# A change to a kernel

A Trainium2 kernel in raw Bass. Each change is traced through the code before it is run; then its result is given, and at the end why.

## The inputs

From the reference program:

~~~python
D_MODEL = 1024
BATCH = 1
SEQ = 256
DEPTH = 2
HEAD_DIM = 64
HGRN_WIDTH = D_MODEL // 4
HGRN_HEADS = HGRN_WIDTH // HEAD_DIM
HGRN_KEY_DIM = HEAD_DIM
HGRN_VAL_DIM = HEAD_DIM
HGRN_KEY_WIDTH = HGRN_HEADS * HGRN_KEY_DIM
HGRN_CHUNK = 64
ATTN_WIDTH = 3 * D_MODEL // 8
ATTN_HEADS = ATTN_WIDTH // HEAD_DIM
DILATED_PAIRS = ((128, 1), (512, 4), (2048, 16))
ATTN_BLOCK = 128
NUM_BUCKETS = 32
MAX_DISTANCE = 2048
SSM_WIDTH = D_MODEL - HGRN_WIDTH - ATTN_WIDTH
SSM_HEADS = SSM_WIDTH // HEAD_DIM
SSM_GROUPS = 2
SSM_STATE = 128
SSM_CONV = 4
SSM_CHUNK = 64
SSM_CONV_CH = SSM_WIDTH + 2 * SSM_GROUPS * SSM_STATE
MIX_WIDTH = HGRN_WIDTH + ATTN_WIDTH + SSM_WIDTH
IN_SIZES = (HGRN_KEY_WIDTH, HGRN_KEY_WIDTH, HGRN_WIDTH, HGRN_WIDTH, ATTN_WIDTH, ATTN_WIDTH, ATTN_WIDTH, SSM_WIDTH, SSM_CONV_CH, SSM_HEADS)
IN_COLS = 2 * HGRN_KEY_WIDTH + 2 * HGRN_WIDTH + 3 * ATTN_WIDTH + SSM_WIDTH + SSM_CONV_CH + SSM_HEADS
PEER_HEADS = 8
PEER_NKEYS = 128
PEER_DKEY = 128
def setup_inputs(seed=0):
    out = dict(first_inputs(seed))
    for name, value in second_inputs(seed + 1).items():
        if name != "x":
            out[name + "_2"] = value
    return out
def setup_inputs(seed=0):
    import zlib
    import numpy as np
    out = dict(_drawn_inputs(seed))
    spreads = {}
    factors = {'hgrn_norm_w': 5.056,
     'q_norm_w': 8.0,
     'k_norm_w': 8.0,
     'rel_bias': 2.783,
     'ssm_d': 4.402,
     'ffn_norm_w': 8.0,
     'ret_gn_2': 8.0,
     'sg_ln_2': 8.0,
     'norm_xa_2': 8.0,
     'norm_mem_2': 8.0,
     'norm_ffn_2': 3.745,
     'final_norm_2': 2.852}
    for name, (base, spread) in spreads.items():
        noise = np.random.default_rng([zlib.crc32(name.encode()), seed]).standard_normal(out[name].shape)
        drawn = base * np.exp(spread * noise) if base else spread * noise
        out[name] = jnp.asarray(drawn.astype(out[name].dtype))
    for name, factor in factors.items():
        out[name] = (out[name] * factor).astype(out[name].dtype)
    return out
~~~

## The kernel

This version passes the check below. Parts that the changes do not touch are left out, as marked.

~~~python
from collections import defaultdict
from contextlib import ExitStack, contextmanager
import numpy as np
import concourse.bass as bass
from concourse import mybir
ALU = mybir.AluOpType
ACT = mybir.ActivationFunctionType
AX = mybir.AxisListType
# ... lines 9 to 14 stand in the diff
TT = T // P
KD = D // P
DEPTH = 2
EPS = 1e-6
NEG = -1e30
BIG = 3e38
HEAD = 64
HG_HEADS, AT_HEADS, SS_HEADS = 4, 6, 6
HG_W, AT_W, SS_W = HG_HEADS * HEAD, AT_HEADS * HEAD, SS_HEADS * HEAD
GROUPS = 2
CONV_CH = SS_W + 2 * GROUPS * 128
CONV_TILES = CONV_CH // P
IN1 = 4 * HG_W + 3 * AT_W + SS_W + CONV_CH + SS_HEADS
BUCKETS, MAX_DISTANCE = 32, 2048
REL = T + P - 1
# ... lines 30 to 36 left out
GROUP = 8
GROUPS_OF_TOKENS = T // GROUP
GATE_BANKS = (0, 2, 6)
FEW = GROUP // 2
SUMS = T // FEW
STAGES = 4
GATES = T * NKEYS // 2
HELD = BLOCKS // 2
# ... lines 45 to 49 left out
LATE_BY = [sum(QUARTER[2 * n + 1] <= 4 * i + 4 for n in range(GROUPS_OF_TOKENS)) for i in range(HELD - LEAD)]
LATE_BY[-1] = GROUPS_OF_TOKENS
# ... lines 52 to 72 left out
HI_SLOTS, RAW_SLOTS, CHUNK_SIZE = 4, 8, 1024
# ... lines 74 to 143 left out
N_SECOND_CONST = 4 * (T + P) + 2 * TT * 32 + P
N_PHASE_CONST = max(N_HYBRID_CONST, N_SECOND_CONST)
class Steps:
    def __init__(self, before=None):
# ... lines 148 to 153 left out
    def count(self, name=None, stream=None):
        counted = stream or self.own_name
        self.counts[counted] += 1
        if name:
            name = self.named(name)
            assert name not in self.steps.marks, name
            self.steps.marks[name] = (counted, [(loop, base[counted]) for loop, _, base in self.path],
                                      self.counts[counted])
        return self.steps.semaphores[counted], 16 if stream else 1
# ... lines 163 to 191 left out
        mine = {name: i for name, i, _ in self.path}
# ... lines 193 to 209 left out
    def at(self, name, back=0):
        if self.steps.known is None:
            return self.steps.semaphores["dma_start"], 1
        marks = self.steps.known.marks
        if self.named(name) in marks:
            return self.value(*marks[self.named(name)], back)
        last = [f"{name}@hybrid{DEPTH - 1}"]
        return self.value(*marks[next(k for k in (name, *last) if k in marks)], back)
    def mine(self, lag=0):
        loops = [(loop, base[self.own_name]) for loop, _, base in self.path]
        return self.value(self.own_name, loops, self.counts[self.own_name] - lag)
def constants():
# ... lines 222 to 245 left out
        at = 2 * (T + P) + REL + n * P
        hybrid[:, at:at + P] = (p // (2 * span) == t // (2 * span)) & (p // span % 2 == 0) & (t // span % 2 == 1)
    second = np.zeros((P, N_SECOND_CONST), np.float32)
    gamma = 1.0 - np.exp2(-5.0 - np.arange(RET_HEADS))
    for h in range(RET_HEADS):
        at = h * (T + P)
        full = np.where(s >= p, np.exp(np.log(gamma[h]) * np.maximum(s - p, 0)), 0) * 64 ** -0.5
        second[:, at:at + T] = full
        second[:, at + T:at + T + P] = full[:, :P]
    at = 4 * (T + P)
    inv = np.float32(10000.0) ** (-np.arange(32, dtype=np.float32) / np.float32(32))
    angle = (np.arange(T, dtype=np.float32)[:, None] * inv[None].astype(np.float32)).reshape(TT, P, 32)
    second[:, at:at + 64] = np.cos(angle).transpose(1, 0, 2).reshape(P, 64)
    second[:, at + 64:at + 128] = np.sin(angle).transpose(1, 0, 2).reshape(P, 64)
    second[:, at + 128:] = s[:, :P] >= p
    return {"common": common, "hybrid_const": hybrid, "second_const": second}
def build(nc, dram, out, steps):
    ctx = ExitStack()
    with ctx:
        def sb(name, shape, dt=F32):
            return ctx.enter_context(nc.sbuf_tensor(name, shape, dt))
        for name in ("vector", "scalar", "tensor", "pool", *(f"dma_w{n}" for n in range(RAW_SLOTS)), "dma_down0", "dma_down1", "dma_up0",
                     "dma_up1", "dma_start", "dma_const", "dma_params", "dma_bias_out", "dma_bias_in", "dma_out", "dma_spill", "dma_front0", "dma_front1", "dma_back", *(f"dma_late{n}" for n in range(STAGES))):
            steps.semaphores[name] = ctx.enter_context(nc.semaphore(name))
        X = sb("x_res", [P, TT, D])
        with nc.sbuf_tensor("h_t", [P, KD, T], F32) as HT:
            pass
        HT_LO = sb("h_t_lo", [P, KD, T], F32R)
        with nc.sbuf_tensor("ring_lo", [P, RAW_SLOTS, CHUNK_SIZE], F32R) as RAW_LO:
            pass
        RING = sb("ring", [P, 2, 4096])
        RAW = RING[:, :, :].rearrange("p a (b n) -> p (a b) n", n=CHUNK_SIZE)
        COMMON = sb("common_sb", [P, N_COMMON])
        with nc.sbuf_tensor("hot_second0", [P, GROUP, 2, P], F32R) as HOT2_EVEN:
            pass
        with nc.sbuf_tensor("h_t_expert", [P, KD, T], F32R) as HT_EXPERT:
            pass
        PHASE = sb("phase_sb", [P, max(N_PHASE_CONST, KD * T)])
        HPAR = sb("hybrid_params", [P, N_HYBRID])
        LB = sb("lower", [P, 16])
        STAT = sb("stat", [P, 128])
# ... lines 287 to 293 stand in the diff
        with ExitStack() as second:
            second.enter_context(nc.sbuf_tensor("before_ya", [P, 3 * 512], F32))
            YA_HI = second.enter_context(nc.sbuf_tensor("ya_hi", [P, 2, T], F32R))
        GELU = sb("gelu", [P, 2, 512])
        COEF_HI, COEF_LO = sb("coef_hi", [P, 2, 512], F32R), sb("coef_lo", [P, 2, 512], F32R)
# ... lines 299 to 307 stand in the diff
                return second.enter_context(nc.sbuf_tensor(name, shape, dt))
            BRANCH_LO = over("branch_lo", [P, KD, T])
            over("before_mem", [P, N_SPAR], F32)
            MT_HI, MT_LO = over("mt_hi", [P, KD, T]), over("mt_lo", [P, KD, T])
            over("before_w", [P, 2 * KD * T], F32)
            W_HI = over("w_hi", [P, HI_SLOTS, CHUNK_SIZE])
            FF_HI, FF_LO = over("ff_hi", [P, KF, T]), over("ff_lo", [P, KF, T])
            over("before_branch", [P, 4112], F32)
            BRANCH_HI = over("branch_hi", [P, 6, T])
        sb("arena_gates", [P, GATES])
        with nc.sbuf_tensor("held_lo", [P, HELD, 512], F32R) as HELD_LO:
# ... lines 319 to 330 stand in the diff
        IOTA, IOTA16 = COMMON[:, 2 * P:3 * P], COMMON[:, 3 * P:3 * P + 16]
        bias_rows = nc.dram_tensor("bias_rows", [AT_HEADS, REL], F32, kind="Internal").ap()
        bias_full = nc.dram_tensor("bias_full", [P, AT_HEADS * (T + P)], F32, kind="Internal").ap()
        late_gates = nc.dram_tensor("late_gates", [P, T * 64], F32, kind="Internal").ap()
        mem_next = nc.dram_tensor("mem_next", [P, KD * T], F32, kind="Internal").ap()
        def carve(start, *sizes):
            pieces = []
            for n in sizes:
                pieces.append(ARENA[:, start:start + n])
                start += n
            assert start <= 32768, start
            return pieces, start
        def split(ap, pattern, **sizes):
            return ap.rearrange(pattern, **sizes)
        (SCR_,), after_scr = carve(0, TT * D)
# ... lines 346 to 348 left out
        HQ, FS, KEY = (split(a, "p (c t) -> p c t", c=2) for a in (HQ, FS, KEY))
# ... lines 350 to 355 left out
        QKSQ, HEADS, HEADS_SQ = (ARENA[:, a:a + n] for a, n in ((QKSQ, 1536), (heads_at, 512), (heads_at + 512, 512)))
# ... lines 357 to 391 left out
        G = split(ARENA[:, 0:GATES], "p (t n) -> p t n", t=T)
# ... lines 393 to 395 left out
        FINAL = ARENA[:, after_scr + N_SPAR:after_scr + N_SPAR + D]
# ... lines 397 to 421 left out
        def weight_block(sp, blocks, tag, l, j):
# ... lines 423 to 425 left out
            for half in range(2):
# ... lines 427 to 430 left out
                ap = bass.AP(tensor=dram[name].tensor, offset=l * (D * cols) + (k0 + first) * P * cols + c0,
# ... lines 432 to 443 left out
        def split_block(sp, l, j, n):
# ... lines 445 to 449 left out
            ap = bass.AP(tensor=dram[name].tensor, offset=l * (D * cols) + k * n * P * cols + c0,
                         ap=[[cols, P], [P * cols, k], [1, w]])
            sp.e.dma_start(front_raw(j, n, RAW), ap).then_inc(*sp.count(f"h{j}c{n}_in", f"dma_w{slot}"))
        def front_high(a, *chunks):
            for j, n in chunks:
# ... lines 455 to 458 left out
                a.e.activation(front_hi(j, n), front_raw(j, n, RAW), ACT.Copy).then_inc(*a.count(f"h{j}c{n}_hi"))
# ... lines 460 to 485 left out
                        for i, (z, y) in enumerate(((x[0], hi), (x[0], lo), (x[1], hi))):
                            m = pe.e.matmul(PS[:, 2 * (j % 2) + t, 0:w], z[:, k * n + kc, o], y[:, kc, :],
                                            start=n == 0 and kc == 0 and i == 0, stop=n == last and kc == k - 1 and i == 2)
            m.then_inc(*pe.count(f"h{j}c{n}_mm"))
            if n == last:
                pe.mark(f"h{j}_mm")
        def peer_block(sp, which, b, slot, l, name=None):
            n = 2 * D
            if which == "down":
                ap = bass.AP(tensor=dram["peer_down"].tensor, offset=l * (NKEYS * NKEYS * D) + b * (2 * P * D),
                             ap=[[D, P], [P * D, 2], [1, D]])
                view = RING[:, slot, 0:n].rearrange("p (j n) -> p j n", j=2)
            else:
                ap = bass.AP(tensor=dram["peer_up"].tensor, offset=l * (NKEYS * NKEYS * D) + b * (2 * D),
# ... lines 500 to 515 stand in the diff
            return 4 + b % 2
        def act_of(b):
            return ARENA[:, GATES + 512 * b:GATES + 512 * (b + 1)]
        def out_slot(b, j):
            return (2 * SPLIT.index(b) + j) % OUT_SLOTS
        def out_slot_free(b, j):
            n = 2 * SPLIT.index(b) + j - OUT_SLOTS
            return f"out_mm{SPLIT[n // 2]}{n % 2}"
        def held_slot(b):
            return HELD_HI[:, SPLIT.index(b) % HELD_SLOTS, :]
        def up_raw(b, j):
            return RING[:, b % 2, (2 + j) * D:(3 + j) * D]
        def enter_add(v, s, t, half):
            v.e.wait_ge(*v.at(f"out_last{t}{half}@hybrid{s - 1}"))
            x = X[:, t, half * 512:(half + 1) * 512]
# ... lines 531 to 537 left out
        def enter_scaled(v, s, weight, t, half):
            v.e.wait_ge(*v.at(f"t{t}{half}@in{s}"))
            w = weight[:, 4 * half:4 * half + 4].unsqueeze(2).broadcast_to([P, 4, P])
# ... lines 541 to 543 left out
        def enter_high(a, s, half):
            for t in range(TT):
                o = (slice(None), slice(4 * half, 4 * half + 4), slice(t * P, (t + 1) * P))
                a.e.wait_ge(*a.at(f"m{t}{half}@in{s}"))
                a.e.activation(HT_HI[o], HT[o], ACT.Copy).then_inc(*a.count(f"h{t}{half}@in{s}"))
# ... lines 549 to 563 left out
        def root_rows(pe, s, diagonal):
            pe.e.wait_ge(*pe.at(f"diagonal@in{s}"))
            pe.e.matmul(PS[:, 4, 0:T], ONES.broadcast_to([P, P]), diagonal, start=True, stop=True) \
# ... lines 567 to 611 left out
        def hybrid_params(p, l):
            p.e.dma_start(HPAR[:, :], bass.AP(tensor=dram["hybrid_par"].tensor, offset=l * (P * N_HYBRID),
                                              ap=[[N_HYBRID, P], [1, N_HYBRID]])) \
                .then_inc(*p.count(None, "dma_params"))
            p.e.dma_start(KEYS[:, :], bass.AP(tensor=dram["sub_keys"].tensor, offset=l * (P * P),
                                              ap=[[P, P], [1, P]])).then_inc(*p.count(f"params@in{l}", "dma_params"))
        def hybrid_pool(p):
            for l in p.layers("hybrid", DEPTH):
# ... lines 620 to 622 left out
                if l == 0:
                    p.e.wait_ge(*p.at("bias_out"))
                    p.e.dma_start(HANK, bass.AP(tensor=bias_rows.tensor, offset=0,
# ... lines 626 to 643 left out
                else:
                    p.e.dma_start(KEYS[:, 0:KD], bass.AP(tensor=dram["second_par"].tensor, offset=SECOND_PARAMS["norm_mix"][0],
                                                         ap=[[N_SECOND, P], [1, KD]])) \
                        .then_inc(*p.count(f"params@in{DEPTH}", "dma_params"))
        def hybrid_scalar(a, l):
# ... lines 649 to 651 left out
            if l == 0:
                a.e.wait_ge(*a.at("bias_mm@in0"))
                a.e.activation(ONE[0:AT_HEADS, 0:REL], PS[0:AT_HEADS, 3, 0:REL], ACT.Copy).then_inc(*a.count("bias_sb@in0"))
# ... lines 655 to 674 left out
            for t in range(TT):
                a.e.activation(HV[:, t, :], PS[:, 2 + t, 0:HG_W], ACT.Copy, scale=STAT[:, 54 + t:55 + t]) \
# ... lines 677 to 688 left out
            if l == 0:
                a.e.wait_ge(*a.at("flip"))
                a.e.activation(BIAS1.rearrange("p (b h) s -> p b (h s)", b=3), PS[:, 4:7, :], ACT.Copy) \
# ... lines 692 to 695 left out
            a.e.activation(CROSS.rearrange("p (i n) -> p i n", i=2), PS[:, 6:8, 0:2 * P], ACT.Copy) \
# ... lines 697 to 700 left out
            a.e.activation(grams[0:CHUNK, :, :, CHUNK:P],
                           PS[0:CHUNK, 4:6, 0:T].rearrange("p i (n t) -> p i n t", t=CHUNK), ACT.Copy) \
# ... lines 703 to 705 left out
            def tokens_out(j):
                _, _, _, c0, w = HYBRID_BLOCKS[j]
                a.e.wait_ge(*a.at(f"h{j}_mm"))
                for t in range(TT):
                    a.e.activation(U[:, t, c0 - 768:c0 - 768 + w], PS[:, 2 * (j % 2) + t, 0:w], ACT.Copy,
# ... lines 711 to 722 left out
            for s in (0, 64):
                a.e.activation(grams[s:s + 32, :, :, s + 32:s + 64],
                               PS[s:s + 32, 6:8, :].rearrange("p i (n t) -> p i n t", t=P)[:, :, :, s + 32:s + 64],
                               ACT.Copy).then_inc(*a.count("merge32" if s else None))
# ... lines 727 to 741 left out
            a.e.activation(HEADS, PS[:, 4, :], ACT.Copy).then_inc(*a.count())
# ... lines 743 to 746 left out
            for c0, c1, w in ((0, 2, STAT[:, 57:58]), (2, 3, STAT[:, 57:58]), (3, 4, hpar("k_norm")), (4, 6, hpar("k_norm"))):
                a.e.activation(QKT[:, c0:c1, :].rearrange("p c t -> p (c t)"),
                               PS[:, 5 + c0 // 2, (c0 % 2) * T:(c0 % 2) * T + (c1 - c0) * T], ACT.Copy, scale=w) \
                    .then_inc(*a.count("qkt" if c1 == 6 else None))
            def taps(tiles, ready):
                a.e.wait_ge(*a.at(ready))
                for c in tiles:
                    a.e.activation(XC[:, c, :], XB[:, c, 0:T], ACT.Copy, scale=hpar("conv_w", c, c + 1)) \
# ... lines 755 to 773 left out
            for n in range(5):
                a.e.wait_ge(*a.at(f"pt{n}"))
                w = min(4, 18 - 4 * n) * P
                a.e.activation(PT.rearrange("p h k t -> p (h k t)")[:, n * 512:n * 512 + w], PS[:, PROB_BANKS[n], 0:w],
                               ACT.Copy).then_inc(*a.count(f"pt{n}_ev"))
# ... lines 779 to 807 left out
            for t in range(TT):
                a.e.wait_ge(*a.at(f"key_mm{t}"))
                for b in range(4):
                    to = SC[:, t, :, :].rearrange("p (h c) n -> p h c n", c=2)[:, 4 * (b % 2):4 * (b % 2) + 4, b // 2, :]
                    a.e.activation(to, PS[:, 4 - 4 * t + b, :].rearrange("p (h n) -> p h n", h=4), ACT.Copy) \
# ... lines 813 to 816 left out
            for b in range(LEAD):
                act_out(b)
                if b in (2, 8):
                    t = int(b == 8)
                    a.e.wait_ge(*a.at(f"key_numbers{t}"))
                    for c in range(2):
                        half = HALF_KEYS[:, c, :, :].rearrange("p (h k) i -> p h k i", h=PEER_HEADS)
                        a.e.activation(half, TOPF.rearrange("p (h c) k -> p h c k", c=2)[:, :, c, 0::2].unsqueeze(2).broadcast_to(
                            [P, PEER_HEADS, TOPK, TOPK // 2]), ACT.Copy).then_inc(*a.count(f"half_keys{t}" if c else None))
                if b == LEAD - 2:
                    a.e.wait_ge(*a.at("best_off"))
                    a.e.activation(BESTV, OFF, ACT.Exp).then_inc(*a.count("best_exp"))
            def hot_high(n):
                a.e.wait_ge(*a.at(f"mask{n}"))
                if n >= 2:
                    a.e.wait_ge(*a.at(f"sum{2 * n - 3}"))
                for j in range(GROUP):
                    at = n * GROUP + j
                    a.e.activation(HOT2[n % 2][:, j, 0, :], MASK[:, j, :], ACT.Copy,
                                   scale=PARTS[:, at, 0:1].bitcast(F32)) \
                        .then_inc(*a.count(f"hot_high{n}" if j == GROUP - 1 else None))
            def gates_high(s):
# ... lines 839 to 846 stand in the diff
                        act_out(b)
            for n in range(GROUPS_OF_TOKENS + 1):
                if n >= 2:
                    gates_high(2 * n - 3)
                    acts_out(2 * n - 3)
                if n < GROUPS_OF_TOKENS:
                    hot_high(n)
                if n:
                    gates_high(2 * n - 2)
                    acts_out(2 * n - 2)
            gates_high(SUMS - 1)
            for b in range(LEAD, HELD):
                if 4 * (b - LEAD) + 3 > QUARTER[SUMS - 2]:
                    act_out(b)
            def high(which, slot, name):
                to = DOWN_HI if which == "down" else UP_HI
                a.e.activation(to[:, slot, :], raw(which, slot), ACT.Copy).then_inc(*a.count(name))
            def up_high(b, j):
                a.e.wait_ge(*a.at(f"up_in{b}{j}" if b >= 2 else f"up_in{b}"))
                if SPLIT.index(b) < 2:
                    a.e.wait_ge(*a.at(f"sum{SUMS - 1}"))
                if 2 * SPLIT.index(b) + j >= OUT_SLOTS:
# ... lines 869 to 877 stand in the diff
                    if SPLIT.index(b + 1) >= HELD_SLOTS:
                        a.e.wait_ge(*a.at(f"out_mm{SPLIT[SPLIT.index(b + 1) - HELD_SLOTS]}1"))
                    a.e.activation(held_slot(b + 1), act_of(b + 1), ACT.Copy).then_inc(*a.count(f"held_hi{b + 1}"))
                    up_high(b + 1, 1)
                if b == HELD - 10:
                    a.e.activation(HT_EXPERT[:, :, :], HT[:, :, :], ACT.Copy).then_inc(*a.count("ht_hi"))
                if b in (HELD - 7, HELD - 4):
                    slot = int(b == HELD - 4)
                    a.e.wait_ge(*a.at("out_mm151"))
                    a.e.wait_ge(*a.at(f"down_in{HELD + slot}"))
                    high("down", slot, f"down_hi_first{slot}")
            a.e.wait_ge(*a.at("up_first0"))
            a.e.wait_ge(*a.at(f"out_mm{HELD - 5}1"))
            high("up", 0, "up_hi_first")
            def gelu(b, name):
                a.e.activation(GELU[:, b, :], PS[:, 4 + b, :], ACT.Gelu_apprx_tanh).then_inc(*a.count(name))
            def coef_high(b, name):
                a.e.activation(COEF_HI[:, b, :], GELU[:, b, :], ACT.Copy).then_inc(*a.count(name))
            a.e.wait_ge(*a.at("act_in_first"))
            with a.loop("peer", BLOCKS // 4 - 1):
# ... lines 898 to 901 left out
                high("down", 0, "down_hi0")
# ... lines 903 to 907 left out
                high("up", 1, "up_hi1")
# ... lines 909 to 912 left out
                high("down", 1, "down_hi1")
# ... lines 914 to 918 left out
                high("up", 0, "up_hi0")
# ... lines 920 to 927 left out
            high("up", 1, "up_hi_last")
# ... lines 929 to 933 left out
        def hybrid_tensor(pe, l):
# ... lines 935 to 1064 left out
            for h in range(SS_HEADS):
                m = pe.e.matmul(PS[:, 5 + h // 2, (h % 2) * T:(h % 2 + 1) * T],
                                IDENT[0:SS_HEADS, h:h + 1].broadcast_to([SS_HEADS, P]), DT[0:SS_HEADS, 4, :],
# ... lines 1068 to 1112 left out
            for j, n in QUERY_ORDER:
                if (j, n) == (10, 1):
                    query_turn(1)
                if (j, n) == (10, 2):
                    pe.e.wait_ge(*pe.at("n2_diagonal"))
                    pe.e.matmul(PS[:, 4, 0:T], ONES.broadcast_to([P, P]), DIAGONAL, start=True, stop=True) \
# ... lines 1119 to 1138 left out
            def sums(s):
# ... lines 1140 to 1143 left out
                if s >= 3:
                    pe.e.wait_ge(*pe.at(f"low{s - 3}"))
                for j in range(FEW):
                    k, at = s % 2 * FEW + j, j % 2 * T
                    m = pe.e.matmul(PS[:, bank + j // 2, at:at + T], HOT1[:, n % 2, k, :],
# ... lines 1149 to 1167 left out
            for t in range(TT):
                for c in range(3):
                    m = pe.e.transpose(PS[:, t, c * P:(c + 1) * P], HKR[:, t, c, :], IDENT)
                m.then_inc(*pe.count(f"hk_t{t}"))
            for n in range(4 * (HELD - LEAD)):
                act_quarter(LEAD + n // 4, n % 4)
                for s in range(SUMS):
                    if QUARTER[s] == n:
                        sums(s)
# ... lines 1177 to 1258 left out
        def lower_bounds(v):
# ... lines 1260 to 1265 left out
            v.e.tensor_tensor(off, off, LB[:, 0:2].unsqueeze(1).broadcast_to([P, DEPTH, 2]), ALU.mult) \
# ... lines 1267 to 1273 left out
        def hybrid_vector(v, l):
            def bc(ap, n):
                return ap.unsqueeze(2).broadcast_to([P, ap.shape[1], n])
# ... lines 1277 to 1316 left out
            rows = ROOT.unsqueeze(1).broadcast_to([P, 2, T])
# ... lines 1318 to 1332 left out
            late = FS.rearrange("p c t -> p (c t)").rearrange("p (n i) -> p n i", i=2)
            flat_q, flat_k = (a.rearrange("p c t -> p (c t)") for a in (HQ, KEY))
            v.e.tensor_tensor(w[:, :, 1], flat_q.rearrange("p (n i) -> p n i", i=2)[:, :, 1], late[:, :, 1], ALU.mult) \
# ... lines 1336 to 1345 left out
            def fall(span, to):
                n = T // span
                b = SUM.rearrange("p (n s) -> p n s", n=n)
                v.e.tensor_tensor(to, b, b[:, :, span - 1:span].broadcast_to([P, n, 2 * span]), ALU.subtract) \
                    .then_inc(*v.count(f"fall{span}"))
            v.e.tensor_tensor(W64.rearrange("p c n s -> p (c n) s"), chunks[0],
                              chunks[0][:, :, CHUNK - 1:CHUNK].broadcast_to([P, 8, CHUNK]), ALU.subtract) \
# ... lines 1353 to 1367 left out
            for n, k in ((0, 1), (3, 2)):
                v.e.tensor_tensor(W128[:, :, n, :], W64[:, :, n, :],
                                  rise[:, :, k, CHUNK - 1:CHUNK].broadcast_to([P, 2, CHUNK]), ALU.mult) \
# ... lines 1371 to 1384 left out
            for n, span in enumerate(MASKED + [0]):
# ... lines 1386 to 1391 left out
                v.e.copy_predicated(grams, mask.bitcast(U32).unsqueeze(1).broadcast_to([P, 8, P]),
# ... lines 1393 to 1395 left out
                if l == 0 and n == 1:
                    v.e.wait_ge(*v.at("bias_ev"))
                    v.e.tensor_tensor(BIAS0, BIAS1[:, :, P:T], PHASE[:, T:T + P].unsqueeze(1).broadcast_to([P, AT_HEADS, P]),
                                      ALU.add).then_inc(*v.count())
                if l == 0 and n == 3:
                    v.e.tensor_tensor(BIAS1, BIAS1, PHASE[:, 0:T].unsqueeze(1).broadcast_to([P, AT_HEADS, T]), ALU.add) \
# ... lines 1402 to 1508 left out
            for g in (1, 0):
# ... lines 1510 to 1512 left out
                v.e.tensor_tensor(d, d, PS[:, 4 + 3 * g, 0:T + P].unsqueeze(1).broadcast_to([P, 3, T + P]),
# ... lines 1514 to 1586 left out
                    .then_inc(*v.count("n2_diagonal" if t else None))
            front_low(v, (11, 1), (10, 2), (10, 3))
            v.e.wait_ge(*v.at("n2_rows"))
            v.e.tensor_copy(ROOT, PS[:, 4, 0:T]).then_inc(*v.count())
            front_low(v, (11, 2), (11, 3))
            v.e.wait_ge(*v.mine())
            v.e.tensor_tensor(HT[:, :, :], HT[:, :, :], ROOT.unsqueeze(1).broadcast_to([P, KD, T]), ALU.mult).then_inc(*v.count("ht"))
            for j in (10, 11):
                v.e.wait_ge(*v.at(f"h{j}_mm"))
                for b in range(2):
                    h = 4 * (j - 10) + 2 * b
                    v.e.tensor_tensor(PQ[:, h:h + 2, :], PS[:, 2 * (j % 2) + b, :].rearrange("p (h t) -> p h t", h=2), rows,
                                      ALU.mult).then_inc(*v.count(f"h{j}_ev" if b else None))
            for t in range(TT):
                top_keys(v, t)
# ... lines 1602 to 1624 stand in the diff
                v.e.wait_ge(*v.at(f"mask{n}"))
                v.e.tensor_tensor(HOT2[n % 2][:, :, 1, :], MASK[:, :, :], each(PARTS[:, at:at + GROUP, 1].bitcast(F32)),
                                  ALU.mult).then_inc(*v.count(f"hot_low{n}"))
            def fold(n, w):
                act = ARENA[:, GATES + 512 * n:GATES + 512 * (n + w)].rearrange("p (j t) -> p j t", t=T)
                v.e.wait_ge(*v.at(f"act_ev{n + w - 1}"))
                v.e.tensor_tensor(act, act, G[:, :, 2 * n:2 * (n + w)].rearrange("p t j -> p j t"), ALU.mult) \
                    .then_inc(*v.count(f"fold{n}"))
                for k in range(1, w):
                    v.mark(f"fold{n + k}")
            for n in range(GROUPS_OF_TOKENS):
                hot(n)
            for s in range(SUMS - 4, SUMS):
                gates_low(s)
            v.e.wait_ge(*v.mine())
# ... lines 1640 to 1646 left out
            def low(which, slot, name):
# ... lines 1648 to 1650 left out
            for b in range(HELD):
# ... lines 1652 to 1663 left out
                if b in (HELD - 7, HELD - 4):
                    slot = int(b == HELD - 4)
                    v.e.wait_ge(*v.at(f"down_hi_first{slot}"))
                    low("down", slot, f"down_lo_first{slot}")
            v.e.wait_ge(*v.at("up_hi_first"))
            low("up", 0, "up_lo_first")
            v.e.wait_ge(*v.at(f"late_in{len(BACK) - 1}"))
            def coef(b, n2, name):
                act = GELU[:, b, :].rearrange("p (j t) -> p j t", j=2)
                v.e.tensor_tensor(act, act, G[:, :, bass.ds(n2, 2)].rearrange("p t j -> p j t"), ALU.mult) \
# ... lines 1674 to 1677 left out
            with v.loop("peer", BLOCKS // 4 - 1) as i:
                for b in range(2):
# ... lines 1680 to 1684 left out
                    low("down", b, f"down_lo{b}")
                    v.e.wait_ge(*v.at(f"up_hi{1 - b}"))
                    low("up", 1 - b, f"up_lo{1 - b}")
            for b in range(2):
# ... lines 1689 to 1692 left out
                if b == 0:
                    v.e.wait_ge(*v.at("up_hi_last"))
                    low("up", 1, "up_lo_last")
# ... lines 1696 to 1703 left out
        def top_keys(v, t):
# ... lines 1705 to 1729 left out
            for at, i, n, w in REACH:
                v.e.tensor_tensor(CAND[:, :, at:at + n * w].rearrange("p h (a b) -> p h a b", a=n),
                                  pair[:, :, 0, i:i + n].unsqueeze(3).broadcast_to([P, PEER_HEADS, n, w]),
                                  pair[:, :, 1, 0:w].unsqueeze(2).broadcast_to([P, PEER_HEADS, n, w]), ALU.add) \
# ... lines 1734 to 1742 left out
            v.e.tensor_tensor(OFF[:, t, :].rearrange("p (h k) -> p h k", h=PEER_HEADS), BV,
                              BV[:, :, 0:1].broadcast_to([P, PEER_HEADS, TOPK]), ALU.subtract) \
# ... lines 1745 to 1773 left out
            for c in range(2):
                v.e.copy_predicated(
                    HALF_KEYS[:, c, :, :].rearrange("p (h k) i -> p h k i", h=PEER_HEADS),
                    CHOICE[:, 0, c, :].rearrange("p (h k) -> p h k", h=PEER_HEADS).unsqueeze(3).broadcast_to(
                        [P, PEER_HEADS, TOPK, TOPK // 2]),
                    topf[:, :, c, 1::2].unsqueeze(2).broadcast_to([P, PEER_HEADS, TOPK, TOPK // 2])).then_inc(*v.count())
            for n, w in ((1, 4), (2, 2)):
# ... lines 1781 to 1783 left out
                for c in range(2):
                    v.e.copy_predicated(HALF_KEYS[:, c, :, 0::step],
                                        CHOICE[:, n, c, :].unsqueeze(2).broadcast_to([P, P, w]),
# ... lines 1787 to 1792 left out
                v.e.copy_predicated(HKR[:, t, c, :], CHOICE[:, 3, c, :], HALF_KEYS[:, c, :, 4]).then_inc(*v.count())
        def choice_gates(v):
            v.e.wait_ge(*v.at("best_exp"))
            v.e.wait_ge(*v.mine())
            v.e.tensor_reduce(STAT[:, 0:16], BESTV.rearrange("p t (h k) -> p (t h) k", h=PEER_HEADS), AX.X, ALU.add) \
                .then_inc(*v.count())
            v.e.wait_ge(*v.mine())
            v.e.reciprocal(STAT[:, 16:32], STAT[:, 0:16]).then_inc(*v.count())
            v.e.wait_ge(*v.mine())
            for t in range(TT):
                v.e.tensor_tensor(HKR[:, t, 2, :].rearrange("p (h k) -> p h k", h=PEER_HEADS),
                                  BESTV[:, t, :].rearrange("p (h k) -> p h k", h=PEER_HEADS),
                                  STAT[:, 16 + 8 * t:24 + 8 * t].unsqueeze(2).broadcast_to([P, PEER_HEADS, TOPK]),
                                  ALU.mult).then_inc(*v.count("hkr" if t else None))
            for t in range(TT):
# ... lines 1808 to 1815 stand in the diff
            return ap.unsqueeze(2).broadcast_to([P, ap.shape[1], TOPK])
        def chunk_view(g, w, which):
            return which.rearrange("p (k w) -> p k w", w=w)
        def done(*key):
            return f"c{AT[key]}_mm"
        def load_chunk(sp, g):
            _, src, l, k0, k, c0, w = CHUNKS[g]
            if g >= RAW_SLOTS:
                sp.e.wait_ge(*sp.at(f"c{g - RAW_SLOTS}_mm"))
            cols = COLUMNS[src]
            ap = bass.AP(tensor=dram[src].tensor, offset=l * (ROWS.get(src, D) * cols) + k0 * P * cols + c0,
                         ap=[[cols, P], [P * cols, k], [1, w]])
            sp.e.dma_start(RAW[:, g % RAW_SLOTS, :].rearrange("p (k w) -> p k w", w=w), ap) \
                .then_inc(*sp.count(f"c{g}_in", f"dma_w{g % RAW_SLOTS}"))
        def split_scalar(a, g):
# ... lines 1831 to 1833 left out
            a.e.activation(W_HI[:, g % HI_SLOTS, :], RAW[:, g % RAW_SLOTS, :], ACT.Copy).then_inc(*a.count(f"c{g}_hi"))
# ... lines 1835 to 1853 left out
        def norm_high(a, tag, pieces=PIECES):
            for t, half in pieces:
                a.e.wait_ge(*a.at(f"{tag}_m{t}{half}"))
                a.e.activation(HT_HI[:, 4 * half:4 * half + 4, t * P:(t + 1) * P],
                               HT[:, 4 * half:4 * half + 4, t * P:(t + 1) * P], ACT.Copy) \
# ... lines 1859 to 1904 left out
        def scaled_piece(v, tag, banks, weight, t, half):
            v.e.wait_ge(*v.at(f"{tag}_t{t}{half}"))
            w = weight[:, 4 * half:4 * half + 4].unsqueeze(2).broadcast_to([P, 4, P])
# ... lines 1908 to 1910 left out
        def low_piece(v, tag, t, half, to=HT_LO):
# ... lines 1912 to 1915 left out
        def norm_low(v, tag, banks, weight, to=HT_LO):
# ... lines 1917 to 1945 left out
        def second_pool(p):
            def params(l, name):
                p.e.dma_start(SPAR[:, 0:N_SECOND],
                              bass.AP(tensor=dram["second_par"].tensor, offset=l * (P * N_SECOND),
# ... lines 1950 to 1957 left out
            for l in range(DEPTH):
                p.e.dma_start(MEMW[:, l * n:(l + 1) * n],
                              bass.AP(tensor=dram["second_par"].tensor, offset=l * (P * N_SECOND) + o,
# ... lines 1961 to 1970 left out
            p.e.dma_start(FINAL, bass.AP(tensor=dram["final_norm_2"].tensor, offset=0, ap=[[0, P], [1, D]])) \
                .then_inc(*p.count("final_in", "dma_params"))
        def second_scalar(a):
# ... lines 1974 to 1979 left out
            def out_of_bank(to, bank, name, func=ACT.Copy, scale=1.0):
# ... lines 1981 to 1991 left out
            def mem_high(l, ready):
                for t, half in PIECES:
                    o = (slice(None), slice(4 * half, 4 * half + 4), slice(t * P, (t + 1) * P))
                    a.e.wait_ge(*a.at(ready(t, half)))
                    a.e.activation(MT_HI[o], MT[o], ACT.Copy).then_inc(*a.count(f"mt{l}_h{t}{half}"))
            for l in range(DEPTH):
# ... lines 1998 to 2033 left out
                for j in MIXED:
# ... lines 2035 to 2046 left out
                    if j == 13:
                        a.e.wait_ge(*a.at(f"conv{l}"))
                        a.e.activation(YA_HI[:, :, :], YA, ACT.Copy).then_inc(*a.count(f"ya{l}_hi"))
                    if j == 14:
                        upto(l, "s", 13, 3)
                        for t in range(TT):
                            o = (slice(None), slice(0, 4), slice(t * P, (t + 1) * P))
                            a.e.wait_ge(*a.at(f"rr{l}_m{t}"))
                            a.e.activation(BRANCH_HI[o], RT[o], ACT.Copy).then_inc(*a.count(f"rr{l}_h{t}"))
                        for t in range(TT):
                            a.e.wait_ge(*a.at(f"yc{l}_t{t}"))
                            a.e.activation(BRANCH_HI[:, 4:6, t * P:(t + 1) * P],
                                           PS[:, 6 + t, 0:2 * P].rearrange("p (k n) -> p k n", k=2), ACT.Copy) \
                                .then_inc(*a.count(f"yc{l}_h{t}"))
                    to, c0, func = ((QKVG, 0, ACT.Copy) if j == 6 else (QKVG, 512, ACT.Copy) if j == 7 else
# ... lines 2062 to 2068 left out
                for half in range(2):
                    upto(l, *(("b", 1, 1), ("o", 1, 0))[half])
                    for t in range(TT):
                        a.e.wait_ge(*a.at(f"mg{l}_t{t}{half}"))
                        a.e.activation(HT_HI[:, 4 * half:4 * half + 4, t * P:(t + 1) * P],
                                       PS[:, MERGE_BANKS[half] + t, :].rearrange("p (k n) -> p k n", k=4), ACT.Copy) \
# ... lines 2075 to 2150 left out
                for n in range(D_FF // 256):
# ... lines 2152 to 2162 left out
                    a.e.activation(wide(FF_HI[:, 2 * n:2 * n + 2, :]), FF[:, n % 2, :], ACT.Copy) \
                        .then_inc(*a.count(f"ff_hi{l}{n}"))
                upto(l, "w", 1, KF // 2 - 1)
        def second_tensor(pe):
# ... lines 2167 to 2217 left out
            for l in range(DEPTH):
# ... lines 2219 to 2396 left out
                def ff_root():
                    wait("ff_diagonal")
                    pe.e.matmul(PS[:, 6, 0:T], ONES.broadcast_to([P, P]), FF_DIAGONAL, start=True, stop=True) \
# ... lines 2400 to 2435 left out
        def second_vector(v):
# ... lines 2437 to 2475 left out
            def mem_scaled(l, to, name):
                for t, half in PIECES:
                    v.e.wait_ge(*v.at(f"mem_t{t}{half}"))
                    w = MEMW[:, l * KD + 4 * half:l * KD + 4 * half + 4].unsqueeze(2).broadcast_to([P, 4, P])
# ... lines 2480 to 2488 left out
            for l in range(DEPTH):
                if l == 0:
# ... lines 2491 to 2520 left out
                    v.e.tensor_tensor(ABC[:, 0:2, :], PS[:, 0, :].rearrange("p (c t) -> p c t", c=2),
                                      SQUARE.unsqueeze(1).broadcast_to([P, 2, T]), ALU.mult).then_inc(*v.count("ax0_ev"))
# ... lines 2523 to 2547 left out
                if l == 0:
                    v.e.wait_ge(*v.at(done(0, "s", 2, 1)))
                    v.e.tensor_tensor(ABC[:, 2:4, :], PS[:, 2, :].rearrange("p (c t) -> p c t", c=2),
                                      ROOT.unsqueeze(1).broadcast_to([P, 2, T]), ALU.mult).then_inc(*v.count("ab0_ev"))
# ... lines 2552 to 2554 left out
                v.e.tensor_tensor(WSM, spar("sg_w").rearrange("p (g n) -> p g n", g=4),
                                  tri.unsqueeze(1).broadcast_to([P, 4, P]), ALU.mult).then_inc(*v.count())
# ... lines 2557 to 2566 left out
                C, S = ([w[:, t, :].unsqueeze(1).broadcast_to([P, 8, 32]) for t in range(TT)] for w in (cos, sin))
# ... lines 2568 to 2593 left out
                v.e.tensor_tensor(VN, VN, spar("sg_ln").unsqueeze(1).broadcast_to([P, TT, 256]), ALU.mult) \
# ... lines 2595 to 2614 left out
                for t in range(TT):
                    v.e.wait_ge(*v.at(f"rr{l}_t{t}"))
                    w = spar("ret_gn").unsqueeze(2).broadcast_to([P, 4, P])
# ... lines 2618 to 2669 left out
                def softmax(h, *key):
# ... lines 2671 to 2681 left out
                    v.e.tensor_tensor(SX[:, h, :, :], SX[:, h, :, :],
                                      STAT[:, 24 + c:26 + c].unsqueeze(2).broadcast_to([P, TT, T]), ALU.mult) \
# ... lines 2684 to 2723 left out
                for n in range(D_FF // 256):
                    if l:
# ... lines 2726 to 2728 left out
                        v.e.tensor_tensor(SILU[:, n % 2, :].rearrange("p (c t) -> p c t", c=2),
                                          PS[:, 2 * (n % 2), :].rearrange("p (c t) -> p c t", c=2),
                                          FF_ROOT.unsqueeze(1).broadcast_to([P, 2, T]), ALU.mult) \
# ... lines 2732 to 2755 left out
        def _(eng):
# ... lines 2757 to 2764 left out
            for l in sp.layers("hybrid", DEPTH):
                for j in range(len(HYBRID_BLOCKS)):
                    for n in range(4):
                        if (j, n) in FRONT:
                            split_block(sp, l, j, n)
                    if j == 1:
                        sp.e.wait_ge(*sp.at("bias_mm@in0"))
                        sp.e.wait_ge(*sp.at("hybrid_start"))
                        sp.e.dma_start(PHASE[:, 0:N_HYBRID_CONST], dram["hybrid_const"]) \
                            .then_inc(*sp.count("phase_in", "dma_const"))
                n = len(HYBRID_BLOCKS)
                for b in range(2):
                    sp.e.wait_ge(*sp.at(f"h{n - 2 + b}_mm"))
                    peer_block(sp, "down", b, b, l, f"down_in{b}")
                    peer_block(sp, "up", b, b, l, f"up_in{b}")
                for b in range(2, HELD + 2):
                    sp.e.wait_ge(*sp.at(f"act_mm{b - 2}"))
                    peer_block(sp, "down", b, b % 2, l, f"down_in{b}")
# ... lines 2783 to 2789 stand in the diff
                        sp.e.wait_ge(*sp.at(f"up_lo{b - 2}{j}" if b - 2 in SPLIT else f"out_mm{b - 2}{j}"))
                        ap = bass.AP(tensor=dram["peer_up"].tensor, offset=l * (NKEYS * NKEYS * D) + b * (2 * D) + j * D,
                                     ap=[[NKEYS * D, P], [1, D]])
                        sp.e.dma_start(up_raw(b, j), ap).then_inc(*sp.count(f"up_in{b}{j}", f"dma_w{2 + 2 * (b % 2) + j}"))
                    if b - 2 in BACK:
                        k, n = BACK[b - 2], GATES // len(BACK)
                        if k == 0:
                            sp.e.wait_ge(*sp.at(f"fold{HELD - 1}"))
                            for late in range(GROUPS_OF_TOKENS - STAGES, GROUPS_OF_TOKENS):
                                sp.e.wait_ge(*sp.at(f"late_out{late}"))
                        sp.e.dma_start(ARENA[:, k * n:(k + 1) * n], late_gates[:, k * n:(k + 1) * n]) \
                            .then_inc(*sp.count(f"late_in{k}", "dma_back"))
                for b in range(2):
                    sp.e.wait_ge(*sp.at(f"up_lo{HELD - 2 + b}1"))
                    peer_block(sp, "up", HELD + b, b, l, f"up_first{b}")
# ... lines 2805 to 2831 left out
        def _(eng):
# ... lines 2833 to 2840 left out
            a.e.activation(SCR[:, 0, :], SCR[:, 0, :], ACT.Copy, scale=STAT[:, 54:55]).then_inc(*a.count("result0"))
        @block.tensor
        def _(eng):
            pe = Program(eng, "tensor", steps)
            pe.e.wait_ge(*pe.at("ones"))
            for l in pe.layers("hybrid", DEPTH):
                hybrid_tensor(pe, l)
            second_tensor(pe)
        @block.vector
        def _(eng):
            v = Program(eng, "vector", steps)
            v.e.memset(ONES, 1.0).then_inc(*v.count("ones"))
            v.e.wait_ge(*v.at("bias_in"))
            raw = LB[:, 0:4].rearrange("p (l c) -> p l c", l=DEPTH)
            off = LB[:, 6:10].rearrange("p (l c) -> p l c", l=DEPTH)
            v.e.tensor_tensor(LB[:, 12:14], LB[:, 0:2], LB[:, 2:4], ALU.max).then_inc(*v.count())
# ... lines 2857 to 2862 stand in the diff
            norm_rstd(v, "end")
            eng.tensor_scalar(SCR[:, 1, :], SCR[:, 1, :], STAT[:, 55:56], None, ALU.mult).then_inc(*v.count("result1"))
def columns(rows):
    return np.ascontiguousarray(rows.reshape(DEPTH, -1, P).transpose(0, 2, 1))
def layouts(i):
    i = {k: np.asarray(v) for k, v in i.items()}
    a = {k: i[k] for k in ("x", "w_in", "w_out", "peer_w_query", "peer_up", "rel_bias", "mem_2", "w_in_2", "w_a_out_2",
                           "w_b_out_2", "w_c_out_2", "w_o_2", "xa_q_2", "xa_k_2", "xa_v_2", "xa_o_2", "w1_2", "w3_2",
                           "w2_2", "final_norm_2")}
    a["peer_down"] = i["peer_down"].reshape(DEPTH, NKEYS, NKEYS, KD, P).transpose(0, 2, 4, 3, 1)
    a["sub_keys"] = i["peer_sub_keys"].transpose(0, 1, 3, 2).reshape(DEPTH, P, NKEYS)
    a["lower_bounds"] = i["hgrn_lower_bounds"].reshape(DEPTH * 2, P).T
    def rows(name, n):
        out = np.zeros((DEPTH, P, 1), np.float32)
        out[:, 0:n, 0] = i[name]
# ... lines 2878 to 2913 left out
~~~

## The check

Each version is built for the chip and then run in the instruction-level simulator with its race detector on. The run must end, and the outputs must be finite and agree with the reference within bounds. A version can fail by a data race, a semaphore race, a deadlock, NaN or inf, wrong values, a read of memory that it has not written, or a refusal by the build. The simulator fills memory that was never written with NaN and refuses most reads of bytes that still belong to an earlier tile.

## Change 1, to the kernel above

~~~diff
--- before.py
+++ after.py
@@ -9,6 +9,7 @@
 F32 = mybir.dt.float32
 F32R = mybir.dt.float32r
 U32 = mybir.dt.uint32
+BF16 = mybir.dt.bfloat16
 P = 128
 T = 256
 D = 1024
@@ -287,7 +288,7 @@
         with nc.sbuf_tensor("one_hot", [P, 3072], F32) as ONE:
             pass
         with nc.sbuf_tensor("hot_first", [P, 2, GROUP, P], F32R) as HOT1, \
-                nc.sbuf_tensor("hot_mask", [P, GROUP, P], F32) as MASK:
+                nc.sbuf_tensor("hot_mask", [P, GROUP, P], BF16) as MASK:
             pass
         with nc.sbuf_tensor("out_hi", [P, OUT_SLOTS, D], F32R) as OUT_HI:
             pass
@@ -299,9 +300,15 @@
         KEYS = sb("keys", [P, P])
         with nc.sbuf_tensor("out_lo", [P, OUT_SLOTS, D], F32R) as OUT_LO:
             pass
-        HOT2_ODD, LATE_A = sb("hot_second1", [P, GROUP, 2, P], F32R), sb("late_a", [P, 2, GROUP * 64])
+        HOT2_ODD = sb("hot_second1", [P, GROUP, 2, P], F32R)
+        with nc.sbuf_tensor("hk_first", [P, T], F32) as HK_FIRST, nc.sbuf_tensor("hk_second", [P, T, 2], BF16) as HK_SECOND, \
+                nc.sbuf_tensor("gate_parts", [P, T, 2], F32R) as PARTS:
+            pass
+        sb("parts_room", [P, 4 * T])
         HOT2 = (HOT2_EVEN, HOT2_ODD)
         with nc.sbuf_tensor("arena", [P, 32768], F32) as ARENA:
+            pass
+        with nc.sbuf_tensor("arena_and_late", [P, 32768 + STAGES * GROUP * 64], F32) as GATES_AND_LATE:
             pass
         with ExitStack() as second:
             def over(name, shape, dt=F32R):
@@ -319,12 +326,10 @@
             pass
         DOWN_HI, DOWN_LO = sb("down_hi", [P, 2, 2 * D], F32R), sb("down_lo", [P, 2, 2 * D], F32R)
         UP_HI, UP_LO = sb("up_hi", [P, 2, 2 * D], F32R), sb("up_lo", [P, 2, 2 * D], F32R)
-        with nc.sbuf_tensor("hk_t", [P, 2, T], F32) as HK, nc.sbuf_tensor("gate_parts", [P, T, 2], F32R) as PARTS, \
-                nc.sbuf_tensor("late_b", [P, 2, GROUP * 64], F32) as LATE_B:
-            pass
         with nc.sbuf_tensor("held_hi", [P, HELD_SLOTS, 512], F32R) as HELD_HI:
             pass
         HT_HI = sb("h_t_hi", [P, KD, T], F32R)
+        NUMBERS = sb("numbers", [P, P], BF16)
         PS = ctx.enter_context(nc.psum_tensor("ps", [P, 8, 512], F32))
         IDENT, FLIP = COMMON[:, 0:P], COMMON[:, P:2 * P]
         ONES = LB[:, 4:5]
@@ -500,16 +505,17 @@
                              ap=[[NKEYS * D, P], [1, n]])
                 view = RING[:, slot, n:2 * n]
             sp.e.dma_start(view, ap).then_inc(*sp.count(name, f"dma_{which}{slot}"))
-        def early_gates(s):
-            return ARENA[:, s * FEW * 64:(s + 1) * FEW * 64].rearrange("p (j n) -> p j n", j=FEW)
         def late_stage(n):
-            return (LATE_A, LATE_B)[n // 2 % 2][:, n % 2, :]
-        def late_of(s):
-            return late_stage(s // 2)[:, s % 2 * FEW * 64:(s % 2 + 1) * FEW * 64].rearrange("p (j n) -> p j n", j=FEW)
-        def gate_sums(s, part, late):
+            return 32768 + (n % STAGES if n >= STAGES else n - STAGES) * GROUP * 64
+        def gates_of(s):
+            early, late = s * FEW * 64, late_stage(s // 2) + s % 2 * FEW * 64
+            whole = GATES_AND_LATE[:, early:early + 1]
+            return bass.AP(tensor=whole.tensor, offset=whole.offset,
+                           ap=[whole.ap[0], [late - early, 2], [64, FEW], [1, 64]])
+        def gate_sums(s, part):
             bank = GATE_BANKS[s % 3]
             sums = PS[:, bank:bank + 2, :].rearrange("p b (j i n) -> p (b j) i n", i=2, n=P)
-            return sums[:, :, part, late * 64:(late + 1) * 64]
+            return sums[:, :, part, :].rearrange("p k (h n) -> p h k n", h=2)
         def raw(which, slot):
             return RING[:, slot, 0:2 * D] if which == "down" else RING[:, slot, 2 * D:4 * D]
         def act_bank(b):
@@ -839,8 +845,7 @@
                 if s // 2 >= STAGES and s % 2 == 0:
                     a.e.wait_ge(*a.at(f"late_out{s // 2 - STAGES}"))
                 a.e.wait_ge(*a.at(f"sum{s}"))
-                a.e.activation(early_gates(s), gate_sums(s, 0, 0), ACT.Copy).then_inc(*a.count())
-                a.e.activation(late_of(s), gate_sums(s, 0, 1), ACT.Copy).then_inc(*a.count(f"high{s}"))
+                a.e.activation(gates_of(s), gate_sums(s, 0), ACT.Copy).then_inc(*a.count(f"high{s}"))
             def acts_out(s):
                 for b in range(LEAD, HELD):
                     if (QUARTER[s - 1] if s else -1) < 4 * (b - LEAD) + 3 <= QUARTER[s]:
@@ -869,9 +874,8 @@
                     a.e.wait_ge(*a.at(out_slot_free(b, j)))
                 a.e.activation(OUT_HI[:, out_slot(b, j), :], up_raw(b, j), ACT.Copy).then_inc(*a.count(f"up_hi{b}{j}"))
             for b in range(HELD):
-                if b == 1:
-                    for n in range(GROUPS_OF_TOKENS - STAGES, GROUPS_OF_TOKENS):
-                        a.e.wait_ge(*a.at(f"late_out{n}"))
+                if b < STAGES:
+                    a.e.wait_ge(*a.at(f"late_out{GROUPS_OF_TOKENS - STAGES + b}"))
                 if b + 1 in SPLIT:
                     up_high(b + 1, 0)
                     a.e.wait_ge(*a.at(f"fold{b + 1}"))
@@ -1602,23 +1606,24 @@
             choice_gates(v)
             def gates_low(s):
                 v.e.wait_ge(*v.at(f"high{s}"))
-                v.e.tensor_tensor(early_gates(s), gate_sums(s, 1, 0), early_gates(s), ALU.add).then_inc(*v.count())
-                v.e.tensor_tensor(late_of(s), gate_sums(s, 1, 1), late_of(s), ALU.add).then_inc(*v.count(f"low{s}"))
+                v.e.tensor_tensor(gates_of(s), gate_sums(s, 1), gates_of(s), ALU.add).then_inc(*v.count(f"low{s}"))
             def hot(n):
                 at = n * GROUP
                 numbers = IOTA.unsqueeze(1).broadcast_to([P, GROUP, P])
+                halves = NUMBERS[:, :].rearrange("p (a b) -> p a b", b=2).unsqueeze(1).broadcast_to([P, GROUP, P // 2, 2])
+                second = HK_SECOND[:, at:at + GROUP, :].unsqueeze(2).broadcast_to([P, GROUP, P // 2, 2])
                 def each(ap):
                     return ap.unsqueeze(2).broadcast_to([P, GROUP, P])
                 if n >= 2:
                     v.e.wait_ge(*v.at(f"sum{2 * n - 3}"))
-                v.e.tensor_tensor(HOT1[:, n % 2, :, :], numbers, each(HK[:, 0, at:at + GROUP]), ALU.is_equal) \
+                v.e.tensor_tensor(HOT1[:, n % 2, :, :], numbers, each(HK_FIRST[:, at:at + GROUP]), ALU.is_equal) \
                     .then_inc(*v.count())
                 if n >= 2:
                     gates_low(2 * n - 4)
                 if n:
                     v.e.wait_ge(*v.at(f"hot_high{n - 1}"))
-                v.e.wait_ge(*v.mine(3 if n >= 2 else 1))
-                v.e.tensor_tensor(MASK[:, :, :], numbers, each(HK[:, 1, at:at + GROUP]), ALU.is_equal) \
+                v.e.wait_ge(*v.mine(2 if n >= 2 else 1))
+                v.e.tensor_tensor(MASK[:, :, :].rearrange("p j (a b) -> p j a b", b=2), halves, second, ALU.is_equal) \
                     .then_inc(*v.count(f"mask{n}"))
                 if n >= 2:
                     gates_low(2 * n - 3)
@@ -1808,8 +1813,9 @@
                 v.e.wait_ge(*v.at(f"hk_t{t}"))
                 o = slice(t * P, (t + 1) * P)
                 v.e.tensor_copy(PARTS[:, o, 0], PS[:, t, 2 * P:3 * P]).then_inc(*v.count())
-                v.e.tensor_copy(HK[:, :, o], PS[:, t, 0:2 * P].rearrange("p (c n) -> p c n", c=2)).then_inc(*v.count())
-                v.e.wait_ge(*v.mine(1))
+                v.e.tensor_copy(HK_FIRST[:, o], PS[:, t, 0:P]).then_inc(*v.count())
+                v.e.tensor_copy(HK_SECOND[:, o, :], PS[:, t, P:2 * P].unsqueeze(2).broadcast_to([P, P, 2])).then_inc(*v.count())
+                v.e.wait_ge(*v.mine(2))
                 v.e.tensor_tensor(PARTS[:, o, 1], PS[:, t, 2 * P:3 * P], PARTS[:, o, 0].bitcast(F32), ALU.subtract) \
                     .then_inc(*v.count("hk_read" if t else None))
         def bc16(ap):
@@ -2783,7 +2789,7 @@
                     i = b - 2 - LEAD
                     for n in range(LATE_BY[i - 1] if i > 0 else 0, LATE_BY[i] if i >= 0 else 0):
                         sp.e.wait_ge(*sp.at(f"low{2 * n + 1}"))
-                        sp.e.dma_start(late_gates[:, n * GROUP * 64:(n + 1) * GROUP * 64], late_stage(n)) \
+                        sp.e.dma_start(late_gates[:, n * GROUP * 64:(n + 1) * GROUP * 64], GATES_AND_LATE[:, late_stage(n):late_stage(n) + GROUP * 64]) \
                             .then_inc(*sp.count(f"late_out{n}", f"dma_late{n % STAGES}"))
                 for b in range(2, HELD):
                     for j in range(2):
@@ -2857,6 +2863,8 @@
             v.e.wait_ge(*v.mine())
             v.e.tensor_tensor(off, raw, LB[:, 12:14].unsqueeze(1).broadcast_to([P, DEPTH, 2]), ALU.subtract) \
                 .then_inc(*v.count("lower_off"))
+            v.e.wait_ge(*v.at("start_in"))
+            v.e.tensor_copy(NUMBERS[:, :], IOTA).then_inc(*v.count())
             for l in v.layers("hybrid", DEPTH):
                 hybrid_vector(v, l)
             second_vector(v)
~~~

### Trace

1. Hunks in order.
- BF16 alias added; `MASK` goes from F32 to BF16.
- `LATE_A` is removed. `HK_FIRST`, `HK_SECOND` (BF16, doubled) and `PARTS` go inside a new `parts_room`.
- `GATES_AND_LATE` overlays `ARENA` and runs 2048 words past it. `HK`, the old `PARTS` and `LATE_B` are removed. `NUMBERS` is added after `HT_HI`.
- `late_stage`, `gates_of` and `gate_sums` are rewritten, on PSUM pairs from 0, 2, 6.
- `gates_high` and `gates_low` each become one instruction.
- The held loop waits for one `late_out` in each of four trips.
- `hot` uses pairwise BF16 operands and lag 2. `choice_gates` makes three copies per `t`. The late store reads the new tensor. A copy of `IOTA` is added at the start.

2. Space below the arena. `hk_first` is 256·4 = 1024 bytes, `hk_second` 256·2·2 = 1024, `gate_parts` 256·2·4 = 2048: together 4096, and `parts_room` is 4·256·4 = 4096. The removed `LATE_A` was 2·512·4 = 4096, so the arena does not move. The smaller `MASK` is inside a released block. `NUMBERS` adds 256 bytes; the full total cannot be formed.

3. What lies under words 32768 to 34816? `arena_gates` keeps 16384 words, then `DOWN_HI`, `DOWN_LO`, `UP_HI`, `UP_LO` take 4·4096 = 16384, ending at 32768. Next come `HELD_HI` (512 words a slot) and `HT_HI` (2048 words). So the late stages cover `HELD_HI` and perhaps the front of `HT_HI`. `NUMBERS` begins beyond 32768 + 2048 plus the held slots, so the stages cannot reach it.

4. Stage addresses. T = 256 and FEW = 4 give SUMS 64 and 32 groups. For n = 0, s = 0: early 0, late 32768 − 2048 = 30720, step 30720. For n = 3, s = 6: early 1536, late 32256, step 30720. For n = 4, s = 8: early 2048, late 32768, step 30720. For n = 8: early 4096, late 32768, step 28672. For n = 31, s = 63: early 16128, late 32768 + 1536 + 256 = 34560, last word 34815, inside 34816. Could a step overflow? The Trainium skill's SBUF page has a later step of 32768 refused by a 16-bit field. The largest here is 30720, which closes it.

5. Shapes. `gates_of` is [P, 2, 4, 64]. `gate_sums` merges bank stride 512 with j stride 256 into k = 4 at stride 256, and gives [2 at 64, 4 at 256, 64 at 1]. Word h, k, n goes to token 4s + k, column 64h + n, as the two former instructions did. The stored 512 words keep the order (s%2, j, n), so `late_gates` is unchanged. Three free dimensions also occur in the passing `CAND` addition. `gates_low` has one PSUM input and one SBUF input, which is legal.

6. Do stages 0 to 3 collide with held activations? They cover 30720 to 32768, which is `act_of(28)` to `act_of(31)`. `gates_high(8)` waits for `late_out0`, and `gates_high(14)` for `late_out3`. `act_out(28)` comes through `acts_out(s)` once `QUARTER[s]` reaches 4·(28 − LEAD) + 3. `LEAD` and `QUARTER` are left out. For a lead near the printed indices 2 and 8 and sums spread across the quarters, quarter 67 of 80, for example, falls near s = 53, long after 14. Nothing printed shows a conflict; it rests on those tables not being extreme.

7. Is older data at 30720 still wanted at s = 0? The chain is `hkr`, transposes `hk_t`, DVE copies, `hot`, `mask0`, `hot_high0`, `sum0`, then the ACT write. DVE scratch and PE reads precede it on that chain.

8. Stage reuse. n = 8 reuses n = 4, and `gates_high(16)` waits `late_out4`. The store waits `low{2n+1}`; DVE processes s in order, so `low{2n}` is covered. n + 4 uses the same `dma_late` semaphore, and its `low` lies behind the ACT wait on `late_out{n}`, so two stores never share a count in flight. The retained wait for n = 4 on `late_out0` keeps this true for the first four too.

9. Overwriting the last stages. Stages 28 to 31 sit at slots 0 to 3. In the held loop b = 0 waits `late_out28`, b = 1 `late_out29`, b = 2 `late_out30`, b = 3 `late_out31`. The write at trip b goes to `held_slot(b + 1)`. With an ascending `SPLIT` starting at 1 or later its index is at most b, so slot k is written only after `late_out{28+k}`. `SPLIT` itself is left out, but `b + 1 in SPLIT` from b = 0 fits. If stages reach `HT_HI`, its next ACT write is in the following layer, after trip 3. The reads of `HT_HI` by the query matmuls precede `sum8` on PE.

10. Could these waits deadlock? The stores need only `low63`, which needs `high63`; ACT issues `gates_high(SUMS - 1)` before the held loop. SP reaches the stores through `act_mm`, with the tail `act_out` calls also before the loop. No cycle in the printed lines.

11. `PARTS` and `HK_*` may lie under `OUT_LO`, which overlays `HOT2_ODD` and what follows. The last ACT reader is `hot_high31`, ahead of `up_high` in ACT's queue, and the first `up_high` waits `sum63`. The DVE readers end before `v.mine()` following the last `gates_low`. `OUT_LO` values need `up_hi`, so they come later. Closed.

12. DVE counts. In `hot(n)`, n ≥ 2, the increments after `hot_low{n-1}` are `HOT1` and `low{2n-4}`: two. `mine(2)` therefore reaches `hot_low{n-1}`, the reader of the old `MASK`. For n = 1 only `HOT1` follows, so lag 1. Three was right when `gates_low` counted twice.

13. Same-engine reads. In `choice_gates` after three copies `mine(2)` covers the `PARTS` copy that the subtraction reads. At t = 1 it also covers all of t = 0, so `HOT1` for tokens 0 to 7 reads landed `HK_FIRST`. `mask0` waits lag 1, past `hk_read`, hence `HK_SECOND` and `NUMBERS`. Tokens 128 and up come at n = 16, behind many waits. `hot_low0`, for which `sum0` waits, comes after both HK copies in DVE order, so PE's reuse of the banks is not earlier than before.

14. Values. Second keys and numbers are integers below 128, and a mask is 0 or 1: exact in BF16. `halves` is [P, 8 at 0, 64 at 2, 2 at 1], `second` is [P, 8 at 2, 64 at 0, 2 at 1]; element (j, a, b) compares number 2a + b with key j. `HK_SECOND` gets the key twice, 128·2 elements in and out. `hot_low` mixes BF16 and F32 inputs into F32R; the Vector page describes per-stream conversion to fp32.

15. Start. `v.at("start_in")` needs that mark and must cover `COMMON`. The SP start lines are left out; the name and the `dma_start` semaphore fit a load of the constants. SP's first loads do not visibly depend on DVE, so no cycle shows. The extra DVE count enters every later mark through `count`.

16. Forecast. The riskiest new access is the early stage in blocks 28 to 31, closed by the `late_out` waits in `gates_high(8)` to `gates_high(14)`; next is the held slot write, closed by the per-trip wait. The remaining doubt is in the left-out `start_in`, `SPLIT` and `LEAD` lines. No printed line leads to a failure, so a pass is expected.

Verdict before the run: it passes the check (chance of passing: 80 in 100).

### Result

The version read memory that it had not written, or went out of bounds.

~~~text
RuntimeError: Attempt to read data for sbuf tensor arena (id: 34) accessed memory that's potentially conflicting with
  - arena_and_late (line 311, 
~~~

## Trying a fix

The message refuses a read through `arena` of bytes that belong to `arena_and_late`, the tensor tied to line 311. It is cut after that line number, so the reading instruction is not shown. Change 1 made `gates_of` return an access pattern on `GATES_AND_LATE`; `gates_high` and `gates_low` write words 0 to 16383 through it. `G` is still `ARENA[:, 0:GATES]`, and `fold` multiplies the activations by `G` once the gates are done. The address and data agree, but the owner of the bytes does not. A repair must read the gates through their writer's tensor, so `G` moves to `GATES_AND_LATE`. `coef` also reads `G`, after the `late_in` loads have written the same words through `ARENA`. Those loads would become the same slip reversed, so their destination moves too. The activations are written and read through `ARENA` and stay.

~~~diff
--- before.py
+++ after.py
@@ -395,5 +395,5 @@
         KF_ = split(KF_, "p (c n) -> p c n", c=2)
         HKR = ONE[:, 0:TT * 3 * P].rearrange("p (t c n) -> p t c n", t=TT, c=3)
-        G = split(ARENA[:, 0:GATES], "p (t n) -> p t n", t=T)
+        G = split(GATES_AND_LATE[:, 0:GATES], "p (t n) -> p t n", t=T)
         (SPAR, _, MT, MK, MV, _, Z3, YA, QKVG, ZG, GT, MER, QKR, QKT2, DM, MEMW), _ = carve(
             after_scr, N_SPAR, KD * T, KD * T, KD * T, TT * D, HI_SLOTS * CHUNK_SIZE, N_Z3, 2 * T, TT * 1536,
@@ -2804,5 +2804,5 @@
                             for late in range(GROUPS_OF_TOKENS - STAGES, GROUPS_OF_TOKENS):
                                 sp.e.wait_ge(*sp.at(f"late_out{late}"))
-                        sp.e.dma_start(ARENA[:, k * n:(k + 1) * n], late_gates[:, k * n:(k + 1) * n]) \
+                        sp.e.dma_start(GATES_AND_LATE[:, k * n:(k + 1) * n], late_gates[:, k * n:(k + 1) * n]) \
                             .then_inc(*sp.count(f"late_in{k}", "dma_back"))
                 for b in range(2):
~~~

Both tensors start at one address, so every byte, count and wait stays as it was. `fold` now reads gates through the tensor that wrote them, and `coef` reads loads made through it. Words 30720 to 32767 are rewritten through `ARENA` by `act_out` before `fold` reads them. The space total is unchanged. The remaining risk is a left-out read of gates through `ARENA`, or a later race that the refusal hid; a pass is likely. Chance of passing: 82 in 100.

The patched version was refused by the build.

~~~text
DOES NOT COMPILE: (TensorTensor: I-19873)Source Kernel "program:"File "kernel.py",line 1636 [INTERNAL_ERROR] [NCC_IBIR228] State buffer allocation failed: total size of tensors that need to be allocated in state buffer to execute I-19873 exceeds state buffer per-partition capacity.
Total accessed bytes per partition: 270344
Tensor details:
arena: 131072 Bytes per Partition and total of: 16777216 Bytes in SB
arena_and_late: 139264 Bytes per Partition and total of: 17825792 Bytes in SB
arena: 131072 Bytes per Partition and total of: 16777216 Bytes in SB
SB partition size: 229376
[cut]
~~~

### A second try, on top of the first

The run shows that the first patch fell short; the build stopped before it could be tested for the first fault. The build names a `TensorTensor` at line 1636, which the operands match to `fold`. It adds up the whole tensors that one instruction touches: `arena` has 131072 bytes and `arena_and_late` has 139264, together 270336 of the reported 270344, against 229376. The first patch brought this about, since `fold` kept `act` in `ARENA` while `G` moved to the other handle. Neither handle mix can work: `G` through `ARENA` is refused by the simulator, and both in one instruction by the build. The repair can give gates, late stages and activations one tensor. Moving only `act` would also need its left-out readers, so `ARENA` itself becomes the longer tensor and `GATES_AND_LATE` names it.

~~~diff
--- before.py
+++ after.py
@@ -307,8 +307,7 @@
         sb("parts_room", [P, 4 * T])
         HOT2 = (HOT2_EVEN, HOT2_ODD)
-        with nc.sbuf_tensor("arena", [P, 32768], F32) as ARENA:
+        with nc.sbuf_tensor("arena_and_late", [P, 32768 + STAGES * GROUP * 64], F32) as ARENA:
             pass
-        with nc.sbuf_tensor("arena_and_late", [P, 32768 + STAGES * GROUP * 64], F32) as GATES_AND_LATE:
-            pass
+        GATES_AND_LATE = ARENA
         with ExitStack() as second:
             def over(name, shape, dt=F32R):
~~~

One tensor of 139264 bytes now serves every access, so `fold` names one large tensor and the reader's handle is always the writer's. The start address and the column slices stay, and the longer tensor was already allocated at this place. An instruction that also names other tensors keeps 90112 bytes for them. The risks are a left-out line that takes the whole of `ARENA` or assumes its row length, and a race that was hidden until now. Chance of passing: 85 in 100.

The patched version passed the check.

The run confirms that one name for gates, late stages and activations passes both build and check; no chip ran it. Addresses, instructions and waits stay as change 1 had them, so only the check is quieted, with no overlap given up. The first try's two edits became mere aliases. "The reader's handle is always the writer's" holds for the gates, but `HELD_HI` and `HT_HI` still share words from 32768 under their own names. That `act_out` rewrites words 30720 to 32767 rested on its left-out body.

## Why change 1 failed

The rule comes from the check's own text: the simulator refuses most reads through one tensor of bytes that still belong to another, whatever their address.

Before the change `early_gates` returned slices of `ARENA`, the tensor that `G` reads, and the late halves went to `LATE_A` and `LATE_B`, which the store read through the same names.

The first try met a second rule, of the build: the whole sizes of the different tensors that one instruction names must fit together in a partition, even where they overlap.

On a chip `fold` would read the same bytes, after DVE has waited on its last `gates_low`, so for this fault only the checker objects (not run on a chip).

The trace in hindsight. No step followed the early gates from their new writer to their old reader. Steps 4 and 5 checked only the address and shape of `gates_of`; step 5 says "as the two former instructions did", which holds for the bytes and not for the tensor name. The printed `G = split(ARENA[:, 0:GATES], "p (t n) -> p t n", t=T)`, beside `whole = GATES_AND_LATE[:, early:early + 1]` and the check's sentence on bytes of an earlier tile, showed the failure before the run. Step 16 then ranked timing hazards, and its sentence "No printed line leads to a failure" is false.

Step 3 is also wrong. `HELD_HI` is allocated in a `with … pass`, so it takes no room: `HT_HI` starts at word 32768 as well, and its 8·256 = 2048 words are exactly what the late stages cover, not "perhaps the front". `NUMBERS` starts at 34816, with no held slots between; it still lies clear of the stages, and the patched version keeps this layout.

To carry over. When a change adds a second overlapping tensor over a live buffer, list every remaining read through the old name and check that the bytes were last written under that name; equal addresses and good waits do not satisfy this simulator. Where one instruction would then name both tensors and their whole sizes together exceed a partition, give the buffer a single tensor instead.
